# A change to a kernel

A Trainium2 kernel in Tile. Each change is traced through the code before it is run; then its result is given, and at the end why.

## The inputs

From the reference program:

~~~python
D_MODEL = 1024
BATCH = 1
SEQ = 256
DEPTH = 2
N_A_LAYERS = DEPTH // 2
N_B_LAYERS = DEPTH - N_A_LAYERS
EPS = 1e-6
PLE_DIM = 256
D_FF = ((8 * D_MODEL // 3 + 255) // 256) * 256
A_KEY_DIM = 128
A_HEADS = D_MODEL // A_KEY_DIM
A_VAL_DIM = D_MODEL // A_HEADS
A_WIDTH = A_HEADS * A_KEY_DIM
A_CHUNK = 64
B_HEADS = 16
B_NOPE = 128
B_ROPE = 64
B_VDIM = 128
B_Q_LORA = 512
B_KV_LORA = 256
Q_BLOCK = 128
ROPE_THETA = 10000.0
HEAD_DIM = 64
MOBA_HEADS = D_MODEL // (2 * HEAD_DIM)
NSA_HEADS = D_MODEL // (2 * HEAD_DIM)
NSA_KV_GROUPS = 2
NSA_HPG = NSA_HEADS // NSA_KV_GROUPS
MOBA_BLOCK = 256
MOBA_TOPK = 3
CMP_LEN = 32
CMP_STRIDE = 16
SLC_BLOCK = 64
SLC_TOPN = 16
WINDOW = 512
Q_CHUNK = 128
RMS_EPS = 1e-6
NEG = -1e9
FORCE_BONUS = 1e4
MOBA_W = MOBA_HEADS * HEAD_DIM
NSA_W = NSA_HEADS * HEAD_DIM
KV_W = NSA_KV_GROUPS * HEAD_DIM
SPLITS = [MOBA_W] * 4 + [NSA_W] + [KV_W] * 6 + [3 * NSA_HEADS] + [NSA_W]
D_IN = sum(SPLITS)
_drawn_inputs = setup_inputs
def setup_inputs(seed=0):
    out = dict(first_inputs(seed))
    for name, value in second_inputs(seed + 1).items():
        if name != "x":
            out[name + "_2"] = value
    return out
def setup_inputs(seed=0):
    import zlib
    import numpy as np
    out = dict(_drawn_inputs(seed))
    spreads = {}
    factors = {'a_out_gain': 4.461,
     'kv_norm_in': 8.0,
     'kv_latent_norm': 8.0,
     'b_q_norm': 8.0,
     'b_ada_2': 2.849,
     'pe_k_2': 8.0}
    for name, (base, spread) in spreads.items():
        noise = np.random.default_rng([zlib.crc32(name.encode()), seed]).standard_normal(out[name].shape)
        drawn = base * np.exp(spread * noise) if base else spread * noise
        out[name] = __import__('jax').numpy.asarray(drawn.astype(out[name].dtype))
    for name, factor in factors.items():
        out[name] = (out[name] * factor).astype(out[name].dtype)
    return out
~~~

## The kernel

This version passes the check below. Parts that the changes do not touch are left out, as marked.

~~~python
import math
from contextlib import ExitStack, contextmanager
import numpy as np
import concourse.bass as bass
import concourse.tile as tile
from concourse import bass_isa
from concourse import mybir
from concourse._compat import with_exitstack
F32 = mybir.dt.float32
F32R = mybir.dt.float32r
BF = mybir.dt.bfloat16
I32 = mybir.dt.int32
AF = mybir.ActivationFunctionType
OP = mybir.AluOpType
AX = mybir.AxisListType
D = 1024
FF = 2816
EPS = 1e-6
BIG = 2.0 ** 100
NEGM = -1e30
# ... lines 21 to 26 stand in the diff
    1008981770, 1005959600, 1001931932, 998911607, 995049016, 991652109, 988353832, 984533390,
    981668463, 977573004, 974350870, 970790693, 967166816, 964208661, 960132947, 957076594]
C_DIST, C_DISTC, C_OKC, C_INVF, C_SGN, C_ID, C_MASK, C_COLS = (
    0, 384, 414, 416, 417, 418, 546, 1314)
def constants():
# ... lines 32 to 35 left out
    for i, m in enumerate((1, 2, 4, 8, 16)):
# ... lines 37 to 45 left out
    for a in range(2):
# ... lines 47 to 49 left out
        c[:, C_OKC + a] = tt >= 31
# ... lines 51 to 57 left out
class Builder:
    def __init__(self, ctx, tc, a, stop=None):
        self.tc, self.nc, self.a, self.stop = tc, tc.nc, a, stop
        pool = lambda n, b, **k: ctx.enter_context(tc.tile_pool(name=n, bufs=b, **k))
# ... lines 62 to 66 left out
        self.t2p = pool("t2", 5)
        self.h32p = pool("h32", 2)
        self.junkp = pool("junk", 1)
        self.t1p = pool("t1", 3)
        self.pp = pool("P", 4)
        self.ptp = pool("PT", 2)
        self.biasp = pool("bias", 2)
# ... lines 74 to 92 stand in the diff
        return self.t4(dt, name).rearrange("p (k n) -> p k n", k=k)
    def t4hl(self, name):
        return [self.t4v(4, F32R, name) for _ in range(2)]
    def t2(self, dt=F32, name="t2"):
        return self.t2p.tile([128, 512], dt, name=name, tag="t2")
    def t1(self, dt=F32, name="t1"):
        return self.t1p.tile([128, 256], dt, name=name, tag="t1")
    def prob(self):
# ... lines 101 to 114 stand in the diff
        for view, ap in parts:
            nc.sync.dma_start(out=view(raw), in_=ap)
        if self.then:
# ... lines 118 to 121 left out
        for k in range(0, nk, per):
# ... lines 123 to 125 left out
            for src, dst in order or [(lambda r: r,) * 2]:
                x = src(raw[:, k:k + m])
                nc.scalar.copy(out=dst(hl[0]), in_=x)
# ... lines 129 to 131 left out
    def kunit(self, w, k0, nk, c0, n, **how):
        ap = w[k0 * 128:(k0 + nk) * 128, c0:c0 + n].rearrange("(k p) n -> p k n", p=128)
        return self.unit([(lambda r: r, ap)], nk, n, **how)
    @staticmethod
# ... lines 136 to 144 stand in the diff
    @contextmanager
    def group(self, on=True):
        self.ngrp += 1
        keep, self.grp = self.grp, self.ngrp if on else self.grp
        yield
# ... lines 150 to 159 stand in the diff
        for _, fn in due:
            fn()
    def weave(self, main, extra):
        keep, self.steps = self.steps, []
# ... lines 164 to 167 left out
        self.steps = keep
        k = 0
        for i, m in enumerate(ms):
            self.steps.append(m)
            while k < len(es) and (k + 1) * n <= (i + 1) * len(es) + n // 2:
                self.steps.append(es[k])
                k += 1
    def flush(self):
        st, W, wait = self.steps, {}, []
        n = len(st)
        def load(j):
            if j < n:
                W[j] = st[j].load() if st[j].load else None
        begun = set()
        def begin(j, t):
            if st[j].first and (j, t) not in begun:
                begun.add((j, t))
                st[j].first(t)
        def second():
            j = wait.pop(0)
            w = W.pop(j)
            if st[j].tok:
                begin(j, 1)
                st[j].tok(1, w)
                self.event()
            if st[j].joint:
                st[j].joint(w)
                self.event()
        for j in range(AHEAD):
            load(j)
        for i in range(n):
            g = st[i].grp
            if st[i].tok:
                begin(i, 0)
                st[i].tok(0, W[i])
                self.event()
            load(i + AHEAD)
            wait.append(i)
            last = g is not None and (i + 1 == n or st[i + 1].grp != g)
            while wait and (last or len(wait) > LAG) and (last or g is None or st[wait[0]].grp != g):
                if last and len(wait) == 1 and i + 1 < n:
                    begin(i + 1, 0)
                second()
        while wait:
# ... lines 212 to 217 stand in the diff
        self.idt = const.tile([128, 128], F32, name="idt")
        nc.scalar.dma_start(out=self.idt, in_=a["consts"][:, C_ID:C_ID + 128])
        self.X = [const.tile([128, D], F32, name=f"X{t}") for t in range(2)]
# ... lines 221 to 231 left out
    def setup_rest(self):
        nc, a = self.nc, self.a
        self.C = self.const.tile([128, C_ID], F32, name="C")
        nc.scalar.dma_start(out=self.C, in_=a["consts"][:, :C_ID])
# ... lines 236 to 240 left out
    def columns(self, name, rows):
        nc = self.nc
        R, o = self.t1(name="rows")[:, :128], 0
        for n, pat in rows:
            ap = self.a[n].rearrange(pat, **({"r": 2} if "r" in pat else {"p": 128}))
            nc.scalar.dma_start(out=R[o:o + ap.shape[0]], in_=ap)
            self.go[n] = name, o
            o += ap.shape[0]
        ps = self.tr()[:, :o]
# ... lines 250 to 255 left out
    def stat(self, t, g, ss):
        junk = self.junkp.tile([128, 512], BF, name="junk", tag="junk")
        self.nc.scalar.activation(out=junk, in_=self.X[t][:, g * 512:(g + 1) * 512], func=AF.Square, scale=D ** -0.5,
                                  accum_out=ss[:, g:g + 1])
    def after(self, t, g, nxt):
# ... lines 261 to 276 left out
        ss = self.ss[t]
# ... lines 278 to 287 left out
        self.src[t] = X
# ... lines 289 to 295 left out
    def rsqrt(self, ss, w=1):
# ... lines 297 to 304 left out
    def rstd(self, src, n):
        junk, ss = self.junkp.tile([128, 512], BF, name="junk", tag="junk"), self.small(1, "ss")
        self.nc.scalar.activation(out=junk[:, :n], in_=src, func=AF.Square, scale=n ** -0.5, accum_out=ss)
        return self.rsqrt(ss)
    def put_T(self, t, src, nk, outs, shift=None):
# ... lines 310 to 328 left out
        self.nc.scalar.copy(out=dst[0], in_=src)
        self.nc.vector.tensor_tensor(out=dst[1], in0=src, in1=dst[0], op=OP.subtract)
    def norm(self, t, gains, shift=None, more=()):
        with self.tc.high_priority(offset=HPT):
            self.put_T(t, self.src[t], 8, list(more) + [(gains, self.hT_dst)], shift)
        return self.r[t]
    def tsl(self, v, k, t):
        return [x[:, k, t * 128:(t + 1) * 128] for x in v]
    def ffn(self, l, j, nxt, r=None):
# ... lines 338 to 340 left out
        S = {} if r is None else r
        def aT(k, t):
            return self.tsl(S["aT", k // 4], k % 4, t)
        def first(t):
            S["r", t] = self.norm(t, gains)
        def put(t, c, u, m):
            ps = self.tr().rearrange("p (k n) -> p k n", k=4)
            for k in range(m):
                nc.tensor.transpose(ps[:, k], u[:, k * 128:(k + 1) * 128], self.idt)
# ... lines 350 to 352 left out
        for c in range(6):
            n = 512 if c < 5 else 256
            nk = 1024 // n
            for k0 in range(0, 8, nk):
                def load(c=c, k0=k0, n=n, nk=nk):
                    parts = []
                    for g in range(2):
                        ap = w1[k0 * 128:(k0 + nk) * 128, g * FF + c * 512:g * FF + c * 512 + n]
                        parts.append((lambda r, g=g: r.rearrange("p k (g n) -> p k g n", g=2)[:, :, g],
                                      ap.rearrange("(k p) n -> p k n", p=128)))
# ... lines 363 to 369 stand in the diff
                        for g, ps in enumerate(banks):
                            self.mm3(ps, self.tsl(self.hT, k0 + k, t), self.cols(w[k], slice(g * 512, (g + 1) * 512)),
                                     k0 + k == 0, k0 + k == 7)
                    if k0 + nk == 8:
                        s, u = self.t2(name="sil"), self.t2(name="au")
                        with self.tc.high_priority(offset=60):
                            nc.scalar.activation(out=s[:, :n], in_=gu[0], func=AF.Silu, scale=S["r", t])
# ... lines 377 to 381 left out
        self.out_proj(22, lambda kp: self.kunit(w2, kp * 2, 2, 0, D), aT, self.residual(0.5, nxt))
    def residual(self, f, nxt="plain"):
        def fin(t, ps):
            X = self.X[t]
            for g in range(2):
                s = slice(g * 512, (g + 1) * 512)
                if f == 1.0:
                    self.nc.vector.tensor_tensor(out=X[:, s], in0=ps[g], in1=X[:, s], op=OP.add)
                else:
                    self.nc.vector.scalar_tensor_tensor(out=X[:, s], in0=ps[g], scalar=f, in1=X[:, s],
                                                        op0=OP.mult, op1=OP.add)
                self.after(t, g, nxt)
        return fin
    def out_proj(self, nk, load, aT, fin, last=2):
        S = {}
# ... lines 397 to 403 stand in the diff
                                 kp == 0 and k == 0, end and k == 1)
                if end:
                    with self.tc.high_priority(offset=60):
                        fin(t, S[t])
            if kp == nk // 2 - last:
                self.ngrp += 1
            keep, self.grp = self.grp, self.ngrp if kp >= nk // 2 - last else self.grp
            self.add(lambda kp=kp: load(kp), tok)
            self.grp = keep
    def act_gemm(self, w, c0, n, fin, first=None, K=8, h=None, **how):
        S = {}
        h = h or (lambda k, t: self.tsl(self.hT, k, t))
        per = min(K, 2048 // n)
        k0 = 0
        while k0 < K:
            nk = min(per, K - k0)
            def tok(t, wt, k0=k0, nk=nk):
                if k0 == 0:
                    S[t] = self.acc()
# ... lines 423 to 425 left out
                if k0 + nk == K:
                    with self.tc.high_priority(offset=60):
                        fin(t, S[t])
            self.add(lambda k0=k0, nk=nk: self.kunit(w, k0, nk, c0, n, **how), tok,
                     first=first if k0 == 0 else None)
            k0 += nk
    def ple(self, l, nxt):
        nc, a = self.nc, self.a
        S = {}
        gains = self.gcol("norm_gains", l * 32 + 24, 8)
        def load_in():
            S["p"] = self.t4(name="pt")[:, :512].rearrange("p (t n) -> p t n", t=2)
            nc.scalar.dma_start(out=S["p"], in_=a["p"][l, 0].rearrange("(t p) n -> p t n", p=128))
            S["pT"] = self.t4v(4, F32R, "pT")
            return self.kunit(a["ple_w_in"][l], 0, 2, 0, D)
        def first_in(t):
            if t:
                return
            for t in range(2):
                ps = self.tr().rearrange("p (k n) -> p k n", k=4)
                for k in range(2):
                    nc.tensor.transpose(ps[:, k], S["p"][:, t, k * 128:(k + 1) * 128], self.idt)
                S["pT", t] = [S["pT"][:, 2 * i:2 * i + 2, t * 128:(t + 1) * 128] for i in range(2)]
# ... lines 449 to 455 stand in the diff
                    self.mm3(ps[g], [x[:, k] for x in S["pT", t]], self.cols(w[k], s), k == 0, k == 1)
                nc.scalar.copy(out=S["in", t][:, s], in_=ps[g])
        def fin(g):
            def f(t, ps):
                s = slice(g * 512, (g + 1) * 512)
                sg, y = self.t2(name="sg"), self.t2(name="y")
                nc.scalar.activation(out=sg, in_=ps, func=AF.Sigmoid, scale=S["r", t])
                nc.vector.tensor_tensor(out=y, in0=S["in", t][:, s], in1=sg, op=OP.mult)
                nc.vector.tensor_tensor(out=self.X[t][:, s], in0=self.X[t][:, s], in1=y, op=OP.add)
                self.after(t, g, nxt)
# ... lines 466 to 468 left out
        self.add(load_in, tok_in, first=first_in)
        with self.group():
            self.act_gemm(a["ple_w_gate"][l], 0, 512, fin(0), first=first)
            self.act_gemm(a["ple_w_gate"][l], 512, 512, fin(1), spare=True)
    def lower_bounds(self):
# ... lines 474 to 476 left out
        mx = self.small(8, "mx")
        e = self.small(16, "e01")
        nc.vector.tensor_tensor(out=mx, in0=l0, in1=l1, op=OP.max)
        nc.vector.tensor_tensor(out=e[:, :8], in0=l0, in1=mx, op=OP.subtract)
        nc.vector.tensor_tensor(out=e[:, 8:], in0=l1, in1=mx, op=OP.subtract)
        nc.scalar.activation(out=e, in_=e, func=AF.Exp)
        nc.vector.tensor_tensor(out=lb[:, 16:24], in0=e[:, :8], in1=e[:, 8:], op=OP.add)
        nc.vector.reciprocal(out=lb[:, 16:24], in_=lb[:, 16:24])
        nc.vector.tensor_tensor(out=lb[:, 0:8], in0=e[:, :8], in1=lb[:, 16:24], op=OP.mult)
        nc.vector.tensor_scalar(out=lb[:, 8:16], in0=lb[:, 0:8], scalar1=-1.0, scalar2=1.0, op0=OP.mult, op1=OP.add)
    def hgrn(self):
        nc, a = self.nc, self.a
        w = a["a_w_in"][0]
        S = {"v": {}, "sg": {}, "fqk": {}, "og": {}}
# ... lines 491 to 496 left out
            def f(t, ps):
                if t == 0:
                    S["v", hg] = self.t4v(2, name="v")
                nc.scalar.copy(out=S["v", hg][:, t], in_=ps)
            return f
        def fin_g(hg):
            def f(t, ps):
                if t == 0:
                    S["sg", hg] = self.t4v(2, name="sg")
                nc.scalar.activation(out=S["sg", hg][:, t], in_=ps, func=AF.Sigmoid)
# ... lines 507 to 533 left out
        def chain(hg):
# ... lines 535 to 548 left out
            def keep(t, ps, lev, wide=False):
                for b, r in enumerate(halves):
                    c = slice(0, 128) if wide and b == 0 else r
                    n = c.stop - c.start
                    nc.vector.copy_predicated(out=accs[t].rearrange("p (h n) -> p h n", h=4)[r, :, c],
                                              mask=S["masks"][r, lev, c][:, None, :].to_broadcast([64, 4, n]),
# ... lines 555 to 596 left out
        def outs(hg):
            accs, sx = S["st", hg]
            S["og"][hg] = self.t4hl("og")
            for t in range(2):
# ... lines 601 to 606 left out
                sq, ss, o = self.t2(name="sq"), self.small(4, "ss4"), self.t2(name="o")
# ... lines 608 to 614 left out
        def put(hg, t, ov):
            pt = self.tr().rearrange("p (k n) -> p k n", k=4)
# ... lines 617 to 649 left out
        for name, turn in (("cosT", 0.25), ("sinT", 0.0)):
# ... lines 651 to 674 left out
    def shared_kv(self):
        nc, a, const = self.nc, self.a, self.const
        S = {}
# ... lines 678 to 686 left out
        def fin(t, ps):
# ... lines 688 to 694 left out
        def put(t, c):
            self.put_T(t, c, 2, [(self.gcol("kv_latent_norm", 0, 2), lambda g: self.ckvT)])
            if t == 1:
                pt = self.tr()[:, :256]
                for u in range(2):
                    nc.tensor.transpose(pt[:, u * 128:(u + 1) * 128], S["c", u][:, 256:384], self.idt)
                self.rope(pt, 1.0, self.krT)
        with self.group():
            self.act_gemm(a["kv_w_down"], 0, 320, fin, first=first, h=lambda k, t: self.tsl(kvT[k // 4 * 4], k % 4, t))
        return S
    def exps(self, ps, bias, P, rs, more=0):
        nc = self.nc
        mx = self.small(2, "mx")
        for t, s in enumerate((slice(0, 128), slice(128, 384))):
            o = s.start + (t + 1) * more
            nc.vector.tensor_tensor_reduce(out=P[:, s], in0=ps[:, o:o + s.stop - s.start], in1=bias[:, s], scale=-1.0,
                                           scalar=3e38, op0=OP.add, op1=OP.min, accum_out=mx[:, t:t + 1])
            nc.scalar.activation(out=P[:, s], in_=P[:, s], func=AF.Exp, scale=-1.0, bias=mx[:, t:t + 1],
                                 accum_out=rs[:, t:t + 1])
    def scaled(self, P, r):
        for t, s in enumerate((slice(0, 128), slice(128, 384))):
            self.nc.vector.tensor_scalar(out=P[:, s], in0=P[:, s], scalar1=r[:, t:t + 1], scalar2=None, op0=OP.mult)
    def softmax(self, ps, bias):
        P, rs, ri = self.prob()[:, :384], self.small(2, "rs"), self.small(2, "ri")
        self.exps(ps, bias, P, rs)
        self.nc.vector.reciprocal(out=ri, in_=rs)
        self.scaled(P, ri)
# ... lines 722 to 727 stand in the diff
        PT = self.ptp.tile([128, 384], F32, name="PT", tag="PT")
        nc.scalar.copy(out=PT, in_=pt)
        return PT
    def mla(self):
        nc, a = self.nc, self.a
        S = {}
        gains = self.gcol("norm_gains", 32 + 8, 8)
        cqT = [x[:, 0:4] for x in self.hT]
        def make_mask(_):
            cmask = S["mask"] = self.t4(name="cmask")[:, :384]
            nc.vector.tensor_scalar(out=cmask, in0=self.C[:, C_DIST:C_DIST + 384], scalar1=1e6, scalar2=NEGM,
# ... lines 739 to 741 left out
        def fin_dq(t, ps):
            c = self.t2(name="cq")
            nc.scalar.activation(out=c, in_=ps, func=AF.Copy, scale=S["r", t])
# ... lines 745 to 747 left out
        scale = 192.0 ** -0.5
        def kv_up(g):
            def tok(t, w):
                if t == 0:
                    S["V", g] = self.t4(name="V").rearrange("p (t n) -> p t n", t=2)
                ps = self.acc()
                for k in range(2):
                    self.mm3(ps.rearrange("p (h n) -> p h n", h=4), self.tsl(self.ckvT, k, t),
                             [x.rearrange("p (h c n) -> p h c n", h=4, c=2)[:, :, 1] for x in w[k]], k == 0, k == 1)
                nc.vector.tensor_copy(out=S["V", g][:, t], in_=ps)
            def joint(w):
                KT = S["K", g] = self.t4(name="KT").rearrange("p (h n) -> p h n", h=4)
                for h2 in range(2):
                    ps = self.acc()
                    for i in range(2):
                        for k in range(2):
                            c = (2 * h2 + i) * 256
                            self.mm3(ps[:, i * 256:(i + 1) * 256], self.cols(w[k], slice(c, c + 128)),
                                     [x[:, k] for x in self.ckvT], k == 0, k == 1)
                    nc.vector.tensor_copy(out=KT[:, 2 * h2:2 * h2 + 2], in_=ps.rearrange("p (h n) -> p h n", h=2))
            return tok, joint
        def load_q(c0):
            src = lambda r: r.rearrange("p k (h n) -> p k h n", h=2)
            order = [(lambda r: src(r)[:, :, :, 0:128], lambda r: src(r[:, :, 0:256])),
                     (lambda r: src(r)[:, :, :, 128:192], lambda r: src(r[:, :, 256:384]))]
            ap = a["b_w_uq"][0][:, c0:c0 + 384].rearrange("(k p) n -> p k n", p=128)
            return self.unit([(lambda r: r, ap)], 4, 384, order)
        def q_up(g, h2):
            def joint(w):
                qT = self.t2(name="qT").rearrange("p (h n) -> p h n", h=2)
                ps = self.acc()
                for i in range(2):
                    for k in range(4):
                        self.mm3(ps[:, i * 256:(i + 1) * 256], self.cols(w[k], slice(i * 128, i * 128 + 128)),
                                 [x[:, k] for x in cqT], k == 0, k == 3)
                nc.scalar.activation(out=qT, in_=ps.rearrange("p (h n) -> p h n", h=2), func=AF.Copy, scale=scale)
                pr = self.acc()[:, :256]
                for k in range(4):
# ... lines 786 to 795 stand in the diff
            for t, o, nk in ((0, 0, 128), (1, 128, 256)):
                s = slice(t * 128, (t + 1) * 128)
                for i in range(2):
# ... lines 799 to 805 stand in the diff
                    vs = slice((2 * h2 + i) * 128, (2 * h2 + i + 1) * 128)
                    self.mm(po[:, i], V[:, 0, vs], PT[i][:, 0:256], True, False)
                    self.mm(po[:, i, 128:], V[:, 1, vs], PT[i][:, 256:384], False, True)
# ... lines 809 to 815 stand in the diff
        up(0)
        with self.group():
            self.act_gemm(a["b_w_dq"][0], 0, 512, fin_dq, first=first)
        self.add(None, None, make_mask)
        up(1)
        for g in range(4):
            if g > 1:
# ... lines 823 to 831 stand in the diff
        self.mod = {}
    def ada(self, l):
        nc, a = self.nc, self.a
        S = {}
        w = a["w_ada_2"][l]
        def load(c, kp):
            if c == 0 and kp == 0:
                S["acc"] = {}
            if kp == 0:
                S["acc"][c] = self.t4(name="ada")
                nc.gpsimd.memset(S["acc"][c], 0.0)
                nc.scalar.dma_start(out=S["acc"][c][0:1], in_=a["b_ada_2"][l:l + 1, c * 1024:(c + 1) * 1024])
            raw = self.rawp.tile([128, 2048], F32, name="raw", tag="raw")
            ap = w[kp * 256:(kp + 1) * 256, c * 1024:(c + 1) * 1024].rearrange("(k p) n -> p k n", p=128)
            nc.sync.dma_start(out=raw.rearrange("p (k n) -> p k n", k=2), in_=ap)
            return raw
        def joint(c, kp):
            def f(raw):
                s = S["acc"][c]
                for k in range(2):
                    nc.vector.scalar_tensor_tensor(out=s, in0=raw[:, k * 1024:(k + 1) * 1024],
                                                   scalar=self.cs[:, kp * 2 + k:kp * 2 + k + 1], in1=s,
                                                   op0=OP.mult, op1=OP.add)
            return f
        def total(c):
            tot = self.t4(name="tot")
            nc.gpsimd.partition_all_reduce(tot, S["acc"][c], 128, bass_isa.ReduceOp.add)
            if c == 2:
                GP = self.t4(name="GP")
                nc.scalar.dma_start(out=GP, in_=a["g_post_2"][l:l + 1].to_broadcast([128, D]))
# ... lines 862 to 876 left out
    def bias(self, slope):
        b = self.biasp.tile([128, 416], F32, name="bias", tag="bias")[:, :414]
        self.nc.gpsimd.tensor_scalar(out=b, in0=self.C[:, C_DIST:C_DIST + 414], scalar1=-(2.0 ** -(slope + 1)),
                                     scalar2=1.0, op0=OP.mult, op1=OP.mult)
        return b
    def scores(self, ps, q, k, more=0):
# ... lines 883 to 885 left out
    def layer2(self, l):
        nc, a = self.nc, self.a
        w, w_out = a["w_in_2"][l], a["w_out_2"][l]
        S = {}
        fm = {}
        def first(t):
            G, sh, _ = self.mod[l]
# ... lines 893 to 900 left out
        for k0, nk in ((0, 3), (3, 3), (6, 2)):
            def tok(t, wt, k0=k0, nk=nk):
# ... lines 903 to 908 left out
                if k0 == 6:
                    vv = S["v", t] = self.t2(name="vsw")
                    nc.vector.tensor_copy(out=vv[:, :304], in_=S["vv", t][:, :304])
                    gt = S["gt", t] = self.miscp.tile([128, 24], F32, name="gates", tag=f"gates{t}")
# ... lines 913 to 935 left out
        def pair_unit(c0):
            parts, order = [], []
            for g in range(2):
                parts.append((lambda r, g=g: r[:, :, g * 128:(g + 1) * 128],
                              w[:, c0 + g * 256:c0 + g * 256 + 128].rearrange("(k p) n -> p k n", p=128)))
                order.append((lambda r, g=g: r[:, :, g * 128:(g + 1) * 128].rearrange("p k (i n) -> p k i n", i=2),
                              lambda r, g=g: r.rearrange("p k (i g n) -> p k i g n", g=2, i=2)[:, :, :, g]))
            return self.unit(parts, 8, 256, order)
        def load_cmp():
            S["w1"] = []
            w2 = S["w2"] = self.miscp.tile([128, 128], F32, name="w2", tag="w2")
            for b, (n1, n2) in enumerate((("w_ck1_2", "w_ck2_2"), ("w_cv1_2", "w_cv2_2"))):
                w1 = self.t4(name="w1").rearrange("p (j n) -> p j n", j=16)
                nc.scalar.dma_start(out=w1, in_=a[n1][l].rearrange("(j p) n -> p j n", p=128))
                S["w1"].append(w1)
                for i in range(2):
                    nc.scalar.dma_start(out=w2[b * 64:(b + 1) * 64, i * 64:(i + 1) * 64], in_=a[n2][l])
            return self.kunit(w, 0, 8, 2560, 256)
        def cmp(wt):
            ps = two(wt)
            wins = []
            for b, pe in enumerate(("pe_k_2", "pe_v_2")):
                KD = self.t4(name="KD")[:, :514].rearrange("p (g n) -> p g n", g=2)
                for g in range(2):
                    src = ps[g * 64:(g + 1) * 64, b]
                    nc.scalar.copy(out=KD[0:64, g, 1:257], in_=src)
                    nc.scalar.copy(out=KD[64:128, g, 0:256], in_=src)
                kv = KD[:, :, 1:257].rearrange("p g (i j two) -> p g i j two", i=16, two=2)[:, :, :, :, 0]
                W = self.t2(name="win").rearrange("p (a j g i) -> p a j g i", a=2, j=8, g=2)
                for h in range(2):
                    for g in range(2):
                        nc.vector.tensor_tensor(
# ... lines 968 to 975 stand in the diff
                    self.mm(pp[r].rearrange("p (g i) -> p g i", g=2), S["w1"][b][:, j], wins[b][:, h, j % 8, :, h:h + 15],
                            j == 0, j == 15)
            u, z = [self.miscp.tile([128, 30], F32, name=n, tag=n) for n in ("gu", "gz")]
            nc.vector.tensor_copy(out=u, in_=pp)
            nc.vector.tensor_tensor(out=z, in0=u, in1=u, op=OP.mult)
            nc.vector.tensor_scalar(out=z, in0=z, scalar1=0.044715, scalar2=1.0, op0=OP.mult, op1=OP.add)
            nc.vector.tensor_tensor(out=z, in0=z, in1=u, op=OP.mult)
# ... lines 983 to 988 stand in the diff
            for g, r in enumerate(rows):
                nc.vector.tensor_copy(out=S["keys"][0][r, :15], in_=pc[r, g * 15:(g + 1) * 15])
            pv = self.tr()
            for g in range(2):
                self.mm(pv[:15, g * 64:(g + 1) * 64], z[64:128, g * 15:(g + 1) * 15], w2[64:128, 0:64])
            vc = self.miscp.tile([16, 128], F32, name="vcmp", tag="vcmp")
            nc.vector.tensor_copy(out=vc[:15], in_=pv[:15, :128])
            S["cmp"] = vc
        self.add(load_cmp, None, cmp)
        def feat(name, h2, fn):
            def joint(wt):
                ps = two(wt)
                if h2 == 0:
                    fm[name] = self.t4v(4, name=name)
                fn(fm[name][:, 2 * h2:2 * h2 + 2], ps)
            return joint
        def ev_q(o, ps):
            nc.scalar.activation(out=o, in_=ps, func=AF.Copy, scale=0.125)
# ... lines 1007 to 1010 left out
        def put_y(k, po, z):
            if k % 4 == 0:
                S["y", k // 4] = self.t4hl("yT")
# ... lines 1014 to 1029 stand in the diff
                    self.mm(po[r], S["vm"][:, 0, vs[h]], PT[h][:, 0:256], True, False)
# ... lines 1031 to 1042 stand in the diff
            Pcs = [P[0][:, 384:414].rearrange("p (t n) -> p t n", t=2) for P in Ps]
            for b in range(2):
# ... lines 1045 to 1101 stand in the diff
                for g in range(2):
                    o = 512 + g * 256 + kp * 128
                    parts.append((lambda r, g=g: r[g * 64:(g + 1) * 64], w_out[o:o + 128].rearrange("(k p) n -> p k n", p=64)))
                return self.unit(parts, 2, D)
            return self.kunit(w_out, kp * 2 - 4, 2, 0, D, spare=True)
        def fin(t, ps):
            ss, z = self.small(2, "ssy"), []
            for g in range(2):
                junk = self.junkp.tile([128, 512], BF, name="junk", tag="junk")
                nc.scalar.activation(out=junk, in_=ps[g], func=AF.Square, scale=D ** -0.5, accum_out=ss[:, g:g + 1])
                z.append(self.t2(name="z"))
                nc.vector.tensor_tensor(out=z[g], in0=ps[g], in1=self.mod[l][2][:, g * 512:(g + 1) * 512], op=OP.mult)
            r = self.rsqrt((ss[:, 0:1], ss[:, 1:2]))
            for g in range(2):
# ... lines 1116 to 1122 stand in the diff
    b.out = out
    nc = tc.nc
    def done(name):
        if stop != name:
            return False
        b.flush()
        for t in range(2 if stop != "b1" else 0):
            nc.sync.dma_start(out=out[0, t * 128:(t + 1) * 128], in_=b.X[t])
        return True
    late = lambda f: (lambda: b.add(None, None, lambda _: f()))
    b.weave(lambda: b.ffn(0, 0, "pre"), lambda: [late(f)() for f in (b.setup_rest, b.lower_bounds)])
    if done("ffn00"):
        return
    b.hgrn()
    if done("mix0"):
        return
    b.weave(lambda: b.ffn(0, 1, "plain"), late(b.rope_tables))
    if done("ffn01"):
        return
    b.ple(0, "plain")
    if done("ple0"):
        return
    r = b.shared_kv()
    b.add(None, None, lambda _: b.ada_start())
    b.weave(lambda: b.ffn(1, 0, "plain", r), lambda: b.ada(0))
    if done("ffn10"):
        return
    b.mla()
    if done("mix1"):
        return
    b.weave(lambda: b.ffn(1, 1, "plain"), lambda: b.ada(1))
# ... lines 1154 to 1161 stand in the diff
    b.layer2(1)
    b.flush()
_INS = ['x', 'p', 'positions', 'norm_gains', 'ffn_w_in', 'ffn_w_out', 'ple_w_gate', 'ple_w_in', 'a_w_in',
        'a_lb_logits', 'a_out_gain', 'a_w_out', 'kv_norm_in', 'kv_w_down', 'kv_latent_norm', 'kv_w_up', 'b_w_dq',
        'b_q_norm', 'b_w_uq', 'b_w_out', 'final_norm', 'c_2', 'w_ada_2', 'b_ada_2', 'g_pre_2', 'g_post_2', 'w_in_2',
        'w_out_2', 'pe_k_2', 'pe_v_2', 'w_ck1_2', 'w_ck2_2', 'w_cv1_2', 'w_cv2_2']
def kernel(**inputs):
# ... lines 1169 to 1175 left out
    for name, v in arrays.items():
        a[name[3:-5]] = nc.dram_tensor(name, v.shape, mybir.dt.from_np(v.dtype), kind="ExternalInput").ap()
    out = nc.dram_tensor("out_0_dram", (1, 256, D), F32, kind="ExternalOutput").ap()
# ... lines 1179 to 1182 left out
~~~

## The check

Each version is built for the chip and then run in the instruction-level simulator with its race detector on. The run must end, and the outputs must be finite and agree with the reference within bounds. A version can fail by a data race, a semaphore race, a deadlock, NaN or inf, wrong values, a read of memory that it has not written, or a refusal by the build. The simulator fills memory that was never written with NaN and refuses most reads of bytes that still belong to an earlier tile. Tile gives a tile its slot at its first write; tiles of one tag take their slots in the order in which the code first writes them, while other ready work may be reordered; a deadlock over slots is found when the kernel is built.

## Change 1, to the kernel above

~~~diff
--- before.py
+++ after.py
@@ -21,6 +21,8 @@
 LAG = 1
 AHEAD = 2
 HPT = 60
+READY, SOFT, TURNED, WINS, SPACE = 9600, 16000, 4000, 20000, 19000
+AHEAD_OF = 150
 INV_FREQ = [
     1065353216, 1061157137, 1058010522, 1054337179, 1050798235, 1047712803, 1043732615, 1040747895,
     1036831949, 1033475085, 1030116802, 1026341397, 1023510243, 1019364175, 1016180025, 1012562930,
@@ -74,19 +76,11 @@
         self.smallp = pool("small", 12)
         self.miscp = pool("misc", 1)
         self.modp = pool("mod", 2)
-        self.banks = None
-        self.psum(4, 2)
-        ctx.callback(lambda: self.banks.close())
+        self.bankp = pool("bank", 8, space=bass.MemoryType.PSUM)
         self.steps, self.grp, self.ngrp, self.dq = [], None, 0, []
-        self.ss, self.r, self.src, self.pending = {}, {}, {}, None
+        self.clock, self.jobs, self.njobs, self.inside = 0, [], 0, False
+        self.ss, self.r, self.src = {}, {}, {}
         self.setup()
-    def psum(self, acc, att):
-        if self.banks:
-            self.banks.close()
-        self.banks, self.split_banks = ExitStack(), att > 2
-        self.accp, self.attp, self.trp = [
-            self.banks.enter_context(self.tc.tile_pool(name=n, bufs=b, space=bass.MemoryType.PSUM))
-            for n, b in (("acc", acc), ("att", att), ("tr", 8 - acc - att))]
     def t4(self, dt=F32, name="t4"):
         return self.t4p.tile([128, 1024], dt, name=name, tag="t4")
     def t4v(self, k, dt=F32, name="t4"):
@@ -101,14 +95,14 @@
         return self.pp.tile([128, 416], F32, name="P", tag="P")
     def small(self, n, name="sm"):
         return self.smallp.tile([128, 16], F32, name=name, tag="sm")[:, :n]
-    def acc(self, t=0):
-        if t and self.split_banks:
-            return self.att()
-        return self.accp.tile([128, 512], F32, name="acc", tag="acc")
+    def bank(self, name):
+        return self.bankp.tile([128, 512], F32, name=name, tag="bank")
+    def acc(self):
+        return self.bank("acc")
     def att(self):
-        return self.attp.tile([128, 512], F32, name="att", tag="att")
+        return self.bank("att")
     def tr(self):
-        return self.trp.tile([128, 512], F32, name="tr", tag="tr")
+        return self.bank("tr")
     def unit(self, parts, nk, n, order=None, spare=False, pool=False):
         nc = self.nc
         raw = self.rawp.tile([128, 2048], F32, name="raw", tag="raw")[:, :nk * n].rearrange("p (k n) -> p k n", k=nk)
@@ -136,9 +130,12 @@
     def cols(w, s):
         return [x[:, s] for x in w]
     def mm3(self, out, l, r, first, last):
+        self.poll()
+        self.clock += 3 * (r[0].free_size() + 32)
         for i, (x, y) in enumerate(((0, 0), (0, 1), (1, 0))):
             self.nc.tensor.matmul(out, lhsT=l[x], rhs=r[y], start=first and i == 0, stop=last and i == 2)
     def mm(self, out, l, r, start=True, stop=True):
+        self.clock += 4 * r.free_size() * max(l.shape[0], 64) * max(l.free_size(), 64) // 128 ** 2
         self.nc.tensor.matmul(out, lhsT=l, rhs=r, start=start, stop=stop)
     def add(self, load=None, tok=None, joint=None, first=None):
         self.steps.append(Step(load, tok, joint, first, self.grp))
@@ -150,10 +147,21 @@
         self.grp = keep
     def later(self, fn, age=1):
         self.dq.append([age, fn])
-    def run_pending(self):
-        if self.pending:
-            f, self.pending = self.pending, None
-            f()
+    def at(self, cols, fn):
+        self.njobs += 1
+        self.jobs.append((self.clock + cols, self.njobs, fn))
+    def run_job(self):
+        job = min(self.jobs, key=lambda j: j[:2])
+        self.jobs.remove(job)
+        keep, self.inside = self.inside, True
+        job[2]()
+        self.inside = keep
+    def poll(self):
+        while not self.inside and self.jobs and min(j[0] for j in self.jobs) <= self.clock:
+            self.run_job()
+    def until(self, done):
+        while not done():
+            self.run_job()
     def event(self):
         due = [d for d in self.dq if d[0] <= 0]
         self.dq = [[d[0] - 1, d[1]] for d in self.dq if d[0] > 0]
@@ -212,6 +220,7 @@
             second()
         while self.dq:
             self.event()
+        self.until(lambda: not self.jobs)
         self.steps = []
     def setup(self):
         nc, a, const = self.nc, self.a, self.const
@@ -363,7 +372,7 @@
                     return self.unit(parts, nk, 2 * n)
                 def tok(t, w, c=c, k0=k0, n=n, nk=nk):
                     if k0 == 0:
-                        ps = [self.acc(t) for _ in range(2 * n // 512)]
+                        ps = [self.acc() for _ in range(2 * n // 512)]
                         S["ps", t] = ps, [ps[0][:, :n], ps[-1][:, -n:]]
                     banks, gu = S["ps", t]
                     for k in range(nk):
@@ -397,7 +406,7 @@
         for kp in range(nk // 2):
             def tok(t, w, kp=kp):
                 if kp == 0:
-                    S[t] = [self.acc(t) for _ in range(2)]
+                    S[t] = [self.acc() for _ in range(2)]
                 end = kp == nk // 2 - 1
                 for g, k in ((0, 0), (0, 1), (1, 0), (1, 1)) if end else ((0, 0), (1, 0), (0, 1), (1, 1)):
                     self.mm3(S[t][g], aT(kp * 2 + k, t), self.cols(w[k], slice(g * 512, (g + 1) * 512)),
@@ -449,7 +458,7 @@
                 self.split(ps[:, :2], S["pT", t])
         def tok_in(t, w):
             S["in", t] = self.t4(name="pin")
-            ps = [self.acc(t) for _ in range(2)]
+            ps = [self.acc() for _ in range(2)]
             for g in range(2):
                 s = slice(g * 512, (g + 1) * 512)
                 for k in range(2):
@@ -722,6 +731,7 @@
         return P
     def pT_of(self, P):
         nc = self.nc
+        self.clock += 3 * 256
         pt = self.tr()[:, :384]
         for k in range(3):
             nc.tensor.transpose(pt[:, k * 128:(k + 1) * 128], P[:, k * 128:(k + 1) * 128], self.idt)
@@ -786,10 +796,9 @@
                     self.mm3(pr, self.cols(w[k], slice(256, 384)), [x[:, k] for x in cqT], k == 0, k == 3)
                 qr = self.t1(name="qr")
                 self.rope(pr, scale, qr)
-                attend(g, h2, qT, qr)
+                self.at(READY, lambda: attend(g, h2, qT, qr))
             return joint
         def attend(g, h2, qT, qr):
-            self.run_pending()
             KT, V = S["K", g], S["V", g]
             ps = [self.att()[:, :384] for _ in range(2)]
             rows = [slice(i * 64, (i + 1) * 64) for i in range(2)]
@@ -799,7 +808,12 @@
                     self.mm(ps[i][:, o:o + nk], qT[:, i, s], KT[:, 2 * h2 + i, :nk], True, False)
                 for i, r in enumerate(rows):
                     self.mm(ps[i][:, o:o + nk], qr[r, s], self.krT[r, :nk], False, True)
-            PT = [self.pT_of(self.softmax(p, S["mask"])) for p in ps]
+            with self.tc.high_priority(offset=AHEAD_OF):
+                P = [self.softmax(p, S["mask"]) for p in ps]
+            PT = []
+            def turn():
+                PT.extend(self.pT_of(p) for p in P)
+                self.at(TURNED, out)
             def out():
                 po = self.att().rearrange("p (h n) -> p h n", h=2)
                 for i in range(2):
@@ -809,7 +823,8 @@
                 if h2 == 0:
                     S["o", g] = self.t4hl("oT")
                 self.split(po, [x[:, 2 * h2:2 * h2 + 2] for x in S["o", g]])
-            self.pending = out
+                S["done", g * 2 + h2] = True
+            self.at(SOFT, turn)
         def up(g):
             tok, joint = kv_up(g)
             self.add(lambda: self.kunit(a["kv_w_up"], 0, 2, g * 1024, 1024), tok, joint)
@@ -823,9 +838,10 @@
                 up(g)
             for h2 in range(2):
                 self.add(lambda g=g, h2=h2: load_q(g * 768 + h2 * 384), None, q_up(g, h2))
-        self.add(None, None, lambda _: self.run_pending())
-        self.out_proj(16, lambda kp: self.kunit(a["b_w_out"][0], kp * 2, 2, 0, D),
-                      lambda k, t: self.tsl(S["o", k // 4], k % 4, t), self.residual(1.0))
+        def oT(k, t):
+            self.until(lambda: ("done", k // 2) in S)
+            return self.tsl(S["o", k // 4], k % 4, t)
+        self.out_proj(16, lambda kp: self.kunit(a["b_w_out"][0], kp * 2, 2, 0, D), oT, self.residual(1.0))
     def ada_start(self):
         self.cs = self.const.tile([128, 8], F32, name="cs")
         self.nc.scalar.activation(out=self.cs, in_=self.gcol("c_2", 0, 8), func=AF.Silu)
@@ -968,8 +984,10 @@
                             out=W[:, h, :, g].rearrange("p j i -> p i j"), in0=kv[:, g],
                             in1=self.gcol(pe, l * 16 + 8 * h, 8)[:, None, :].to_broadcast([128, 16, 8]), op=OP.add)
                 wins.append(W)
+            self.at(WINS, lambda: hidden(wins))
+        rows = [slice(b * 64, (b + 1) * 64) for b in range(2)]
+        def hidden(wins):
             pp = self.tr()[:, :30]
-            rows = [slice(b * 64, (b + 1) * 64) for b in range(2)]
             for j in range(16):
                 for b, r in enumerate(rows):
                     h = j // 8
@@ -983,6 +1001,8 @@
             nc.scalar.activation(out=z, in_=z, func=AF.Tanh, scale=math.sqrt(2.0 / math.pi))
             nc.vector.tensor_scalar(out=z, in0=z, scalar1=1.0, scalar2=0.5, op0=OP.add, op1=OP.mult)
             nc.vector.tensor_tensor(out=z, in0=z, in1=u, op=OP.mult)
+            self.at(TURNED, lambda: keys_of(z))
+        def keys_of(z):
             pc = self.tr()
             w2 = S["w2"]
             self.mm(pc[:, :30], w2[0:64], z[0:64])
@@ -1014,16 +1034,20 @@
             y = self.t1(name="y32")
             nc.vector.tensor_tensor(out=y, in0=po, in1=z, op=OP.mult)
             self.split(y, [x[:, k % 4] for x in S["y", k // 4]])
+            S["done", k] = True
         def moba(i):
+            self.until(lambda: ("turned", 7 if i < 2 else i - 2) in S)
             q, k = fm["qm"], fm["km"]
-            self.run_pending()
             PT = []
-            rows = [slice(h * 64, (h + 1) * 64) for h in range(2)]
             ps = [self.att()[:, :384] for _ in rows]
             self.scores(ps, [q[r, i] for r in rows], [k[r, i] for r in rows])
-            for h, r in enumerate(rows):
-                PT.append(self.pT_of(self.softmax(ps[h], self.bias(2 * i + h))))
+            with self.tc.high_priority(offset=AHEAD_OF):
+                P = [self.softmax(ps[h], self.bias(2 * i + h)) for h in range(2)]
             vs = [slice((2 * i + h) * 64, (2 * i + h + 1) * 64) for h in range(2)]
+            def turn():
+                PT.extend(self.pT_of(p) for p in P)
+                S["turned", i] = True
+                self.at(TURNED, out)
             def out():
                 po = self.att()[:, :256]
                 for h, r in enumerate(rows):
@@ -1031,12 +1055,11 @@
                 for h, r in enumerate(rows):
                     self.mm(po[r, 128:], S["vm"][:, 1, vs[h]], PT[h][:, 256:384], False, True)
                 put_y(i, po, fm["zm"][:, i])
-            self.pending = out
+            self.at(SOFT, turn)
         def nsa(i):
-            self.run_pending()
+            self.until(lambda: "cmp" in S and (i == 0 or ("turned", 3 + i) in S))
             q = fm["qn"]
             vc = S["cmp"]
-            rows = [slice(g * 64, (g + 1) * 64) for g in range(2)]
             bias = [self.bias(4 * g + i) for g in range(2)]
             rs, ri = [[self.small(6, n) for _ in rows] for n in ("rs6", "ri6")]
             Ps = [[self.prob() for _ in range(2)] for _ in rows]
@@ -1045,57 +1068,70 @@
                 ps = [self.att() for _ in rows]
                 more = 15 * (b == 0)
                 self.scores(ps, [q[r, i] for r in rows], [S["keys"][b][r] for r in rows], more)
+                with self.tc.high_priority(offset=AHEAD_OF):
+                    if b == 0:
+                        for g in range(2):
+                            mx = self.small(2, "mxc")
+                            for t in range(2):
+                                nc.vector.tensor_tensor_reduce(out=Pcs[g][:, t], in0=ps[g][:, 143 * t:143 * t + 15],
+                                                               in1=bias[g][:, 384 + 15 * t:399 + 15 * t], scale=-1.0,
+                                                               scalar=3e38, op0=OP.add, op1=OP.min,
+                                                               accum_out=mx[:, t:t + 1])
+                                nc.scalar.activation(out=Pcs[g][:, t], in_=Pcs[g][:, t], func=AF.Exp, scale=-1.0,
+                                                     bias=mx[:, t:t + 1], accum_out=rs[g][:, 4 + t:5 + t])
+                    for g in range(2):
+                        self.exps(ps[g], bias[g], Ps[g][b], rs[g][:, 2 * b:2 * b + 2], more)
+            with self.tc.high_priority(offset=AHEAD_OF):
+                for g in range(2):
+                    nc.vector.reciprocal(out=ri[g], in_=rs[g])
+                    nc.vector.tensor_tensor(out=ri[g][:, 4:6], in0=ri[g][:, 4:6], in1=self.C[:, C_OKC:C_OKC + 2],
+                                            op=OP.mult)
+                    rv = ri[g].rearrange("p (b t) -> p b t", t=2)
+                    for t in range(2):
+                        gt = S["gt", t][:, (4 * g + i) * 3:(4 * g + i) * 3 + 3]
+                        nc.vector.tensor_tensor(out=rv[:, 0:2, t], in0=rv[:, 0:2, t], in1=gt[:, 1:3], op=OP.mult)
+                        nc.vector.tensor_tensor(out=rv[:, 2:3, t], in0=rv[:, 2:3, t], in1=gt[:, 0:1], op=OP.mult)
+                    for b in range(2):
+                        self.scaled(Ps[g][b], ri[g][:, 2 * b:2 * b + 2])
+                    nc.vector.tensor_tensor(out=Pcs[g], in0=Pcs[g], in1=ri[g][:, 4:6, None].to_broadcast([128, 2, 15]),
+                                            op=OP.mult)
+            O = {}
+            def turn(b):
+                O[b] = [self.pT_of(Ps[g][b]) for g in range(2)]
                 if b == 0:
+                    pt = self.tr()[:15].rearrange("p (g n) -> p g n", g=2)
                     for g in range(2):
-                        mx = self.small(2, "mxc")
                         for t in range(2):
-                            nc.vector.tensor_tensor_reduce(out=Pcs[g][:, t], in0=ps[g][:, 143 * t:143 * t + 15],
-                                                           in1=bias[g][:, 384 + 15 * t:399 + 15 * t], scale=-1.0,
-                                                           scalar=3e38, op0=OP.add, op1=OP.min, accum_out=mx[:, t:t + 1])
-                            nc.scalar.activation(out=Pcs[g][:, t], in_=Pcs[g][:, t], func=AF.Exp, scale=-1.0,
-                                                 bias=mx[:, t:t + 1], accum_out=rs[g][:, 4 + t:5 + t])
-                for g in range(2):
-                    self.exps(ps[g], bias[g], Ps[g][b], rs[g][:, 2 * b:2 * b + 2], more)
-            for g in range(2):
-                nc.vector.reciprocal(out=ri[g], in_=rs[g])
-                nc.vector.tensor_tensor(out=ri[g][:, 4:6], in0=ri[g][:, 4:6], in1=self.C[:, C_OKC:C_OKC + 2], op=OP.mult)
-                rv = ri[g].rearrange("p (b t) -> p b t", t=2)
-                for t in range(2):
-                    gt = S["gt", t][:, (4 * g + i) * 3:(4 * g + i) * 3 + 3]
-                    nc.vector.tensor_tensor(out=rv[:, 0:2, t], in0=rv[:, 0:2, t], in1=gt[:, 1:3], op=OP.mult)
-                    nc.vector.tensor_tensor(out=rv[:, 2:3, t], in0=rv[:, 2:3, t], in1=gt[:, 0:1], op=OP.mult)
-                for b in range(2):
-                    self.scaled(Ps[g][b], ri[g][:, 2 * b:2 * b + 2])
-                nc.vector.tensor_tensor(out=Pcs[g], in0=Pcs[g], in1=ri[g][:, 4:6, None].to_broadcast([128, 2, 15]),
-                                        op=OP.mult)
-            PT = [[self.pT_of(Ps[g][b]) for g in range(2)] for b in range(2)]
-            pt = self.tr()[:15].rearrange("p (g n) -> p g n", g=2)
-            for g in range(2):
-                for t in range(2):
-                    nc.tensor.transpose(pt[:, g, t * 128:(t + 1) * 128], Pcs[g][:, t], self.idt)
-            PTc = self.t2(name="PTc").rearrange("p (g n) -> p g n", g=2)[:15]
-            nc.scalar.copy(out=PTc, in_=pt)
-            def out():
-                po = self.att()[:, :256]
-                for b in range(2):
-                    vs = [slice(b * 152 + g * 64, b * 152 + (g + 1) * 64) for g in range(2)]
-                    for g, r in enumerate(rows):
-                        self.mm(po[r], S["v", 0][:, vs[g]], PT[b][g][:, 0:256], b == 0, False)
-                    for g, r in enumerate(rows):
-                        self.mm(po[r, 128:], S["v", 1][:, vs[g]], PT[b][g][:, 256:384], False, False)
+                            nc.tensor.transpose(pt[:, g, t * 128:(t + 1) * 128], Pcs[g][:, t], self.idt)
+                    O["c"] = self.t2(name="PTc").rearrange("p (g n) -> p g n", g=2)[:15]
+                    nc.scalar.copy(out=O["c"], in_=pt)
+                self.at(TURNED, lambda: out(b))
+            def out(b):
+                if b == 0:
+                    O["po"] = self.att()[:, :256]
+                po, PT = O["po"], O[b]
+                vs = [slice(b * 152 + g * 64, b * 152 + (g + 1) * 64) for g in range(2)]
                 for g, r in enumerate(rows):
-                    self.mm(po[r], vc[:15, r], PTc[:, g], False, True)
+                    self.mm(po[r], S["v", 0][:, vs[g]], PT[g][:, 0:256], b == 0, False)
+                for g, r in enumerate(rows):
+                    self.mm(po[r, 128:], S["v", 1][:, vs[g]], PT[g][:, 256:384], False, False)
+                if b == 0:
+                    turn(1)
+                    S["turned", 4 + i] = True
+                    return
+                for g, r in enumerate(rows):
+                    self.mm(po[r], vc[:15, r], O["c"][:, g], False, True)
                 put_y(4 + i, po, fm["zn"][:, i])
-            self.pending = out
+            self.at(2 * SOFT, lambda: turn(0))
         for h2 in range(2):
             for nm, c0, ev in (("qn", 2048, ev_q), ("zn", 3352, ev_z)):
                 self.add(lambda c=c0 + h2 * 128: pair_unit(c), None, feat(nm, h2, ev))
-            self.add(None, None, lambda _, h2=h2: [nsa(2 * h2 + i) for i in range(2)])
+            self.add(None, None, lambda _, h2=h2: [self.at(READY + i * SPACE, lambda i=i: nsa(2 * h2 + i)) for i in range(2)])
         for h2 in range(2):
             for nm, c0, ev in (("qm", 0, ev_q), ("km", 512, ev_k), ("zm", 1536, ev_z)):
                 self.add(lambda c=c0 + h2 * 256: self.kunit(w, 0, 8, c, 256), None, feat(nm, h2, ev))
-            self.add(None, None, lambda _, h2=h2: [moba(2 * h2 + i) for i in range(2)])
-        self.add(None, None, lambda _: self.run_pending())
+            self.add(None, None, lambda _, h2=h2: [self.at(READY + i * SPACE // 2, lambda i=i: moba(2 * h2 + i))
+                                                   for i in range(2)])
         def load_out(kp):
             if kp < 2:
                 parts = []
@@ -1116,7 +1152,10 @@
                 X = self.X[t][:, g * 512:(g + 1) * 512]
                 nc.vector.scalar_tensor_tensor(out=X, in0=z[g], scalar=r, in1=X, op0=OP.mult, op1=OP.add)
                 self.after(t, g, "out" if l else "pre")
-        self.out_proj(8, load_out, lambda k, t: self.tsl(S["y", 1 - k // 4], k % 4, t), fin, 4)
+        def yT(k, t):
+            self.until(lambda: ("done", (k + 4) % 8) in S)
+            return self.tsl(S["y", 1 - k // 4], k % 4, t)
+        self.out_proj(8, load_out, yT, fin, 4)
 @with_exitstack
 def kernel_body(ctx, tc, a, out, stop=None):
     b = Builder(ctx, tc, a, stop)
@@ -1154,8 +1193,6 @@
     b.ple(1, "final")
     if done("ple1"):
         return
-    b.flush()
-    b.psum(3, 3)
     b.layer2(0)
     if done("b0"):
         return
~~~

### Trace

1. Hunks in order.
- Constants `READY, SOFT, TURNED, WINS, SPACE` and `AHEAD_OF` are added.
- The pools acc/att/tr become one pool `bank` of 8 PSUM banks under one tag. `psum`, `split_banks` and the mid-kernel `b.psum(3, 3)` go.
- `mm3`, `mm` and `pT_of` advance `self.clock`. `mm3` polls first.
- `run_pending` becomes a job list: `at`, `run_job`, `poll`, `until`. `flush` drains it.
- `acc(t)` becomes `acc()` in ffn, out_proj and ple.
- MLA is cut into attend, turn and out. `oT` waits on `("done", k // 2)`.
- cmp is cut into windows, `hidden` and `keys_of`.
- moba and nsa are cut likewise, with `("turned", ..)` and `("done", ..)` keys. `yT` waits on done.

2. Names. `rows` in layer2 is bound before any job runs and equals the removed local slices. `qT, qr` are locals of each `joint` call, so the lambda holds the right tiles. `PT`, `O` and `P` are per call. MLA's `g * 2 + h2` matches `k // 2`, since k = 4g + 2·h2 + i. `(k + 4) % 8` maps k=0..3 to nsa 4..7 and k=4..7 to moba 0..3, which matches `S["y", 1 - k // 4]`. Every consumer has its producer in the code before it.

3. Can `until` empty the list? `min` of no jobs would raise. `nsa(2)` suspended in its `until` must not pop `nsa(3)`, because `nsa(3)` needs `("turned", 6)`, which only the suspended call can lead to. This needs numbers. The body of `two` is left out; its `[128, 2, 256]` result over K=8 suggests 16 `mm3` of 3·(256+32)=864, so 13824 per feature.

4. Start with cmp. `hidden` is due at Tc+20000 and fires after 24 `mm3` (20736). It adds 32·60=1920, and `keys_of` is due at 26656. Two features make 27648, so `cmp` exists before T0, let alone T0+9600. `nsa(0)` does not block.

5. Let T0=0. `nsa(0)` fires at 12 `mm3` = 10368. Scores (body left out, widths from `exps`) cost 2·828+2·768=3192, clock 13560. Its `turn(0)` is due at 45560. `nsa(1)`, due 28600, fires after 18 more `mm3`, at 29112, with 30 of 32 done. The h2=1 jobs are not posted yet, so `until` can pop only `turn(0)`, then `out(0)`, which calls `turn(1)` and sets `("turned", 4)`. Cost 3·1536=4608, then 3192 for its own scores: 36912. Its `turn(0)` is due at 68912.

6. `mm3` 31 brings 37776. `out(1)` of nsa 0, due 37720, runs and adds 2048. `mm3` 32 ends at T1=40688. Now `nsa(2)` is due 50288 and `nsa(3)` 69288. When `nsa(2)` waits for `("turned", 5)`, the smallest job is `turn(0)` at 68912, ahead of `nsa(3)` by 376. The following `out(0)` falls near 57000. So the nesting does not occur, by a thin but deterministic margin. Layer 1 has the same spacing.

7. `nsa(3)` at 69288 finds only nsa 2's jobs, since the moba jobs are posted after three more features, near 102000. `moba(0)`, due about 111500, waits on key 7; nsa 3's turn is due near 109500 and its `out(0)` before `moba(1)` at about 121000. Even a nested `moba(1)` asks only for key 7, and `moba(3)` asks for key 1, never for a suspended call. These waits end.

8. P slots (4). An nsa takes 4 and the next waits for `turn(1)`. moba takes 2, and i waits for i-2. In MLA, attend adds 4608 and `q_up` 12·864=10368. The turn comes 16000 after attend, and attend n+2 comes later than that, so at most four are live.

9. PT slots (2). `turn` takes two and `out` follows within 4000. nsa's `turn(1)` comes after `out(0)`'s reads in code. moba turns are spaced about 9500. Forced running sets `out` from the current clock, hence earlier. No second turn gets in between.

10. Banks. Live in code order: out_proj holds 4 accumulators, a job adds 2 score banks, then one transpose bank or one `po`. `O["po"]` is held from `out(0)` to `out(1)`, while one feature bank and two score banks are open. Eight suffice. Interleaved groups lie in separate banks, and the Trainium skill says `first_mm` clears only the bank and quadrants written. In `po` the `b == 0` start is on rows 0:64 and 64:128, which are different quadrants, and later matmuls there have start false. The sum survives the interruption.

11. t4 slots. The old code already held eight `oT` tiles, V, KT and the mask together (11) at the last MLA attend. The new count at `out(3,0)` is no higher, and at `up(3)` MLA's own tiles are at most 11: oT0..2 (6), V2, KT2, V3, KT3, mask. In layer2, `qn` ends at `nsa(3)`'s scores near 77000, before `km` is first written. In MLA no growth past the old 11 is visible.

12. t2 slots (5): two `vsw` and two windows until `hidden`, plus one transient. In MLA two `qT` may live. That fits, as far as printed.

13. t1 slots (3). `qr` of q00 waits for attend at +9600. The next `q_up` polls last at 11·864=9504, so q01's `rope` runs with the first `qr` still live. Two slots then remain for `rope`'s temporaries and its `out`. If `rope` keeps two t1 temporaries at once with `out`, slots run out in code order and the build would report a deadlock, unless other ready work is reordered and frees one. Its body is left out. `qr` is passed in as destination, so one temporary could be enough for a rotate-and-add, but the printed lines do not show how many it takes.

14. High priority around the softmax only moves ready work. Tile orders the accesses of `P`, `ps` and bias, and a tag's first writes stay in code order. `high_priority` with no matmuls inside cannot break a group. Removing `b.flush()` before layer2 drops only a barrier for the pool change; `layer2` adds its steps to the same list, and ffn/ple leave no jobs.

15. Weighing. No printed line yields a wrong value or race. The riskiest access is `nsa(2)`'s nested wait, closed by `min(self.jobs, key=lambda j: j[:2])` choosing 68912 before 69288. The unseen `rope` temporaries are the residual risk, a deadlock at build. The forecast is a pass.

Verdict before the run: it passes the check (chance of passing: 70 in 100).

### Result

The version passed the check.

## Why change 1 passed

A near version deadlocked:

~~~text
DeadlockException: Deadlock detected!
Tile bias_10552 (needed by I-10553, InstTensorScalarPtr from kernel.py::895) is waiting for a slot of tag 'bias' (without tag= or offset=, a tile's tag is its name) of pool 'bias' (bufs=2); all of that tag's slots are held by bias_10422, bias_10424.
Tile P_10430 (needed by I-10441, InstCustomDveAnt from kernel.py::1074) is waiting for a slot of tag 'P' (without tag= or offset=, a tile's tag is its name) of pool 'P' (bufs=4); all of that tag's slots are held by P_10288, P_10289, P_10290, P_10291.
[cut]
~~~

From that version to this one:

~~~diff
--- before.py
+++ after.py
@@ -1037,4 +1037,5 @@
             S["done", k] = True
         def moba(i):
+            self.until(lambda: ("turned", 7 if i < 2 else i - 2) in S)
             q, k = fm["qm"], fm["km"]
             PT = []
@@ -1046,4 +1047,5 @@
             def turn():
                 PT.extend(self.pT_of(p) for p in P)
+                S["turned", i] = True
                 self.at(TURNED, out)
             def out():
@@ -1056,5 +1058,5 @@
             self.at(SOFT, turn)
         def nsa(i):
-            self.until(lambda: "cmp" in S)
+            self.until(lambda: "cmp" in S and (i == 0 or ("turned", 3 + i) in S))
             q = fm["qn"]
             vc = S["cmp"]
@@ -1116,4 +1118,5 @@
                 if b == 0:
                     turn(1)
+                    S["turned", 4 + i] = True
                     return
                 for g, r in enumerate(rows):
~~~

The easiest place to break is tag `P`, pool depth 4. One `nsa` asks for four tiles through `self.prob()`, and they stay live until `turn(0)` and `turn(1)` have transposed them. The new schedule delays `turn(0)` by `2 * SOFT`, while the next `nsa` is posted only `SPACE` later. What keeps it right is `i == 0 or ("turned", 3 + i) in S` with `S["turned", 4 + i] = True` set after `turn(1)`: all reads of the old four are written before the next four are first written. The unchanged kernel transposed inside the same `nsa` call.

The near version lacked this condition. By the trace's costs, `nsa(0)`'s turn is due at 45560, `nsa(1)` runs at 29112, and, ungated, `nsa(2)` would run at 44400. The message fits: P_10288 to P_10291 are likely one `nsa`'s four; P_10430 belongs to the next, which also holds bias_10422 and bias_10424; the `bias` wait is likely the third `nsa`. The releasing transposes come later in the code; the rest of the cycle is cut. The rule, that a tile needs a free slot of its tag in code order of first writes, comes from the stated check and the message, not a skill page.

On a chip. No chip run of this version is shown, and a pass in the simulator leaves that open.

The trace in hindsight. Step 8 decided it: "the next waits for `turn(1)`", with four `P` slots. Steps 3 to 7 rightly show the new waits end; their clocks recount, including the margin 69288 − 68912 = 376.

Step 9 is false in "moba turns are spaced about 9500". By the trace's costs, `moba(0)` ends its scores at 116640 and `moba(1)`, which runs after `out(1)` of `nsa(3)`, ends its own at 122816. Their turns are due at 132640 and 138816, only 6176 apart. The first turn runs at 133184, so its `out` is due at 138720, just 96 before the second turn. Both are due at the same poll, and `min` takes `out` first, so the step's conclusion holds by that margin.

Step 10 holds in code order. Between `out(0)` and `out(1)` of `nsa(0)`, `nsa(1)` requests `self.att()` for two rows in each of two blocks, but `exps` reads the first block's two banks before the second block's are first written. Even if all four were held at once, `po` and one feature bank would make six, within eight.

Tag `bias`, named in the near message, was never counted. Steps 4 to 7 rest on the left-out bodies of `two` and `scores`, step 13 on `rope`, steps 11 and 12 on partly unseen demand. The pass settles the `rope` slot doubt and these slot counts for the build.

To carry over. When a computation is split into delayed jobs, count for each small tag whether the next job's first writes come in code before the reads that free the previous job's tiles, and check that any gate on this cannot nest into a job that waits for its own caller.
